# A change to a kernel

A Trainium2 kernel in raw Bass. Each change is traced through the code before it is run; then its result is given, and at the end why.

## The inputs

From the reference program:

~~~python
D_MODEL = 1024
BATCH = 1
SEQ = 256
DEPTH = 1
CHUNK = 64
MIX_WIDTH = D_MODEL
ATT_WIDTH = D_MODEL // 2
HD = 64
N_Q = ATT_WIDTH // HD
N_KV = 2
GROUP = N_Q // N_KV
ML_WIDTH = MIX_WIDTH - ATT_WIDTH
ML_H = 4
ML_D = ML_WIDTH // ML_H
CONV_W = 4
ROPE_THETA = 10000.0
ATT_Q_W = N_Q * HD
ATT_KV_W = N_KV * HD
IN_SIZES = (ATT_Q_W, ATT_KV_W, ATT_KV_W, ML_WIDTH, ML_WIDTH, ML_WIDTH, ML_WIDTH, ML_H, ML_H)
IN_WIDTH = ATT_Q_W + 2 * ATT_KV_W + 4 * ML_WIDTH + 2 * ML_H
N_MEM = 256
MEM_HEADS = 4
MEM_HD = D_MODEL // MEM_HEADS
N_EXPERTS = 32
TOP_K = 4
D_FF = D_MODEL
SWIGLU_LIMIT = 7.0
SWIGLU_ALPHA = 1.702
MOE_BLOCK = 256
DEEPNORM_ALPHA = (2.0 * DEPTH) ** 0.25
DEEPNORM_BETA = (8.0 * DEPTH) ** -0.25
LN_EPS = 1e-5
kernel_name = 'hybrid_swa_mlstm_moe_encoder_layer'
_drawn_inputs = setup_inputs
def setup_inputs(seed: int = 0) -> dict:
    key = jax.random.key(seed)
    ks = iter(jax.random.split(key, 32))
    nrm = lambda shape: jax.random.normal(next(ks), shape, jnp.float32)
    L = DEPTH
    beta = DEEPNORM_BETA
    col_scale = np.concatenate([
        np.ones(ATT_Q_W + ATT_KV_W), np.full(ATT_KV_W, beta),
        np.ones(2 * ML_WIDTH), np.full(ML_WIDTH, beta), np.ones(ML_WIDTH + 2 * ML_H)]).astype(np.float32)
    return {
        'x': nrm((BATCH, SEQ, D_MODEL)),
        'mem': nrm((BATCH, N_MEM, D_MODEL)),
        'w_in': nrm((L, D_MODEL, IN_WIDTH)) * (D_MODEL ** -0.5) * jnp.asarray(col_scale),
        'conv_w': nrm((L, CONV_W, 2 * ML_WIDTH)) * (CONV_W ** -0.5),
        'conv_b': 0.02 * nrm((L, 2 * ML_WIDTH)),
        'attn_sinks': 0.5 * nrm((L, N_Q)),
        'b_igate': 0.1 * nrm((L, ML_H)),
        'b_fgate': jnp.linspace(3.0, 6.0, ML_H)[None, :] + 0.1 * nrm((L, ML_H)),
        'mlstm_norm_w': 1.0 + 0.02 * nrm((L, ML_WIDTH)),
        'w_out': nrm((L, MIX_WIDTH, D_MODEL)) * (MIX_WIDTH ** -0.5) * beta,
        'ln1_g': 1.0 + 0.02 * nrm((L, D_MODEL)),
        'ln1_b': 0.02 * nrm((L, D_MODEL)),
        'w_cq': nrm((L, D_MODEL, D_MODEL)) * (D_MODEL ** -0.5),
        'w_ck': nrm((L, D_MODEL, D_MODEL)) * (D_MODEL ** -0.5),
        'w_cv': nrm((L, D_MODEL, D_MODEL)) * (D_MODEL ** -0.5) * beta,
        'w_co': nrm((L, D_MODEL, D_MODEL)) * (D_MODEL ** -0.5) * beta,
        'ln2_g': 1.0 + 0.02 * nrm((L, D_MODEL)),
        'ln2_b': 0.02 * nrm((L, D_MODEL)),
        'w_router': nrm((L, D_MODEL, N_EXPERTS)) * (D_MODEL ** -0.5),
        'b_router': 0.01 * nrm((L, N_EXPERTS)),
        'w_gu': nrm((L, N_EXPERTS, D_MODEL, 2 * D_FF)) * (D_MODEL ** -0.5) * beta,
        'b_gu': 0.02 * nrm((L, N_EXPERTS, 2 * D_FF)),
        'w_down': nrm((L, N_EXPERTS, D_FF, D_MODEL)) * (D_FF ** -0.5) * beta,
        'b_down': 0.02 * nrm((L, N_EXPERTS, D_MODEL)),
        'ln3_g': 1.0 + 0.02 * nrm((L, D_MODEL)),
        'ln3_b': 0.02 * nrm((L, D_MODEL)),
    }
def setup_inputs(seed=0):
    import zlib
    import numpy as np
    out = dict(_drawn_inputs(seed))
    spreads = {}
    factors = {'conv_b': 8.0,
     'attn_sinks': 56.068,
     'b_igate': 64.0,
     'mlstm_norm_w': 23.522,
     'b_router': 7.414,
     'b_gu': 8.0,
     'b_down': 6.277,
     'ln3_g': 8.03,
     'ln3_b': 7.986}
    for name, (base, spread) in spreads.items():
        noise = np.random.default_rng([zlib.crc32(name.encode()), seed]).standard_normal(out[name].shape)
        drawn = base * np.exp(spread * noise) if base else spread * noise
        out[name] = __import__('jax').numpy.asarray(drawn.astype(out[name].dtype))
    for name, factor in factors.items():
        out[name] = (out[name] * factor).astype(out[name].dtype)
    return out
~~~

## The kernel

This version passes the check below. Parts that the changes do not touch are left out, as marked.

~~~python
from contextlib import ExitStack
import concourse.bass as bass
from concourse import mybir
F32 = mybir.dt.float32
BF16 = mybir.dt.bfloat16
I32 = mybir.dt.int32
U32 = mybir.dt.uint32
ALU = mybir.AluOpType
ACT = mybir.ActivationFunctionType
AX_X = mybir.AxisListType.X
P = 128
D = 1024
SEQ = 256
TT = SEQ // P
KT = D // P
CHUNK = 64
NCHUNK = SEQ // CHUNK
HD = 64
N_Q = 8
N_KV = 2
GROUP = N_Q // N_KV
ML_W = 512
ML_H = 4
CONV_W = 4
N_MEM = 256
MEM_H = 4
MEM_HD = D // MEM_H
N_EXP = 32
TOP_K = 4
D_FF = 1024
LIMIT = 7.0
SWIGLU_ALPHA = 1.702
DEEPNORM_ALPHA = 2.0 ** 0.25
LN_EPS = 1e-5
BIG = 1.0e30
C_AQ, C_AK, C_AV, C_MQ, C_MK, C_MV, C_MO, C_GATE = 0, 512, 640, 768, 1280, 1792, 2304, 2816
SLOTS = 32
GROUPS = P // SLOTS
Q = D // GROUPS
MAX_PASSES = N_EXP + (SEQ * TOP_K) // (SLOTS + 1)
EXP_CHUNKS = 6
UNROLL = 2
LOOPS = N_EXP // UNROLL
SLOT = 4096
RING = 12
FRONT_SLOTS = 6
PIECES = ["mq", "mk", "mo", "mv", "akav", "aq", "ck0", "ck1", "wo0", "wo1", "cv0", "cv1", "cq0", "cq1", "co0", "co1"]
RING_ORDER = [6, 7, 4, 5, 0, 1, 10, 9, 8, 2, 3, 11]
E_TRI, E_ROT, E_COS, E_SIN, E_NEG, E_POS, E_PAR = 0, 128, 256, 512, 768, 896, 1024
E_W = 1024 + 8 + 8 + ML_W
L_ID, L_STRICT, L_IOTA, L_ESTRICT, L_EINCL, L_ROWS, L_W = 0, 128, 256, 320, 352, 384, 640
def front_slot(piece):
    n = PIECES.index(piece)
    return n % FRONT_SLOTS, n // FRONT_SLOTS + 1
def layer_program(nc, x, xT, memT, w_in, conv_p, early, early_par, late, w_out, ln_p, w_cq, w_ck, w_cv, w_co,
                  w_router, b_router, w_gu, b_gu, w_down, b_down, out):
    with ExitStack() as ctx:
        def sb(name, shape, dt=F32):
            return ctx.enter_context(nc.sbuf_tensor(name, shape, dt))
        def sem(name):
            return ctx.enter_context(nc.semaphore(name))
# ... lines 62 to 65 left out
        router_w = sb("router_w", [P, KT, N_EXP])
        brow = sb("brow", [P, N_EXP])
        convp = sb("convp", [P, 8, CONV_W + 1])
        gate_w = sb("gate_w", [P, KT, 8])
        bgu3 = sb("bgu3", [P, 2 * D_FF], BF16)
        sm = sb("sm", [P, 400])
        wk = sb("wk", [P, 3424])
        psum = [ctx.enter_context(nc.psum_tensor(f"bank{i}", [P, 512], F32)) for i in range(8)]
        def slot_words(i):
            return ring[:, i * SLOT:(i + 1) * SLOT]
# ... lines 76 to 83 left out
        xk = S11[:, 0:half].rearrange("p (k t) -> p k t", k=KT)
# ... lines 85 to 92 left out
        av = ebuf[:, 1536:2048].rearrange("p (c d) -> p c d", c=4)
# ... lines 94 to 103 left out
        akT = S7[:, 3080:3080 + CHUNK + SEQ]
# ... lines 105 to 154 left out
        gi = sm[:, 0:16].rearrange("p (t g) -> p t g", t=TT)
        gneg = sm[:, 16:24].rearrange("p (t h) -> p t h", t=TT)
        gln = sm[:, 24:32].rearrange("p (t h) -> p t h", t=TT)
# ... lines 158 to 178 left out
        epsc = sm[:, 298:299]
        slot_landed = [sem(f"slot_landed{i}") for i in range(RING)]
        mixer_done = sem("mixer_done")
        x_landed, xT_landed, memT_landed = sem("x_landed"), sem("xT_landed"), sem("memT_landed")
        early_landed, par_landed, late_landed = sem("early_landed"), sem("par_landed"), sem("late_landed")
        conv_landed, gatew_landed, bgu_landed = sem("conv_landed"), sem("gatew_landed"), sem("bgu_landed")
        router_landed, bdown_landed = sem("router_landed"), sem("bdown_landed")
        ln_landed = [sem(f"ln{i}_landed") for i in range(1, 4)]
        zero_done = sem("zero_done")
        pair_ready = [sem("pair_ready0"), sem("pair_ready1")]
        gates_ready, cum_ready, logf_ready = sem("gates_ready"), sem("cum_ready"), sem("logf_ready")
        exp1, ln1s = sem("exp1"), sem("ln1s")
        diag_ready, crow_ready, mdiag_ready, mrow_ready = sem("diag_ready"), sem("crow_ready"), sem("mdiag_ready"), sem("mrow_ready")
        decay_ready, sraw_ready, wts_ready, num_ready = sem("decay_ready"), sem("sraw_ready"), sem("wts_ready"), sem("num_ready")
# ... lines 193 to 210 left out
        dve_step, act_step, pool_step = sem("dve_step"), sem("act_step"), sem("pool_step")
        stored, final_ready = sem("stored"), sem("final_ready")
        def columns(w, c0, n):
            return w[:, c0:c0 + n].rearrange("(k p) n -> p k n", p=P)
        def slot_view(s, n):
            return slot_words(s)[:, 0:KT * n].rearrange("p (k n) -> p k n", k=KT)
        SOURCE = {"mq": (w_in, C_MQ, 512), "mk": (w_in, C_MK, 512), "mo": (w_in, C_MO, 512), "mv": (w_in, C_MV, 512),
                  "akav": (w_in, C_AK, 256), "aq": (w_in, C_AQ, 512)}
        for nm, w in (("ck", w_ck), ("wo", w_out), ("cv", w_cv), ("cq", w_cq), ("co", w_co)):
            for i in range(2):
                SOURCE[f"{nm}{i}"] = (w, 512 * i, 512)
        gu_rows = w_gu.rearrange("e (c p j) n -> e c p (j n)", p=P, j=2)
        down_rows = w_down.rearrange("e (c g p b) n -> e c p g (b n)", p=P, c=2, b=2)
        front_loads = [len(range(s, len(PIECES), FRONT_SLOTS)) if s < FRONT_SLOTS else 0 for s in range(RING)]
        UNITS = ["mq", "mk", "mo", "mv", "akav", "aq", "rotq", "rotk", "ck0", "ck1", "hmT", "pv", "wo0", "wo1",
                 "cv0", "cv1", "x1T0", "x1T1", "cq0", "cq1", "oT0", "oT1", "co_t0", "co_t1", "x2T0", "x2T1", "logit"]
        PAIR_COUNT = {u: (i % 2, i // 2 + 1) for i, u in enumerate(UNITS)}
        TAKES = {u: {"mq": 4, "mk": 4, "rotk": 1, "logit": 1}.get(u, 2) for u in UNITS}
        taken = {u: sem(f"taken_{u}") for u in UNITS}
        def unit_banks(u):
            p_ = PAIR_COUNT[u][0]
            return psum[2 * p_], psum[2 * p_ + 1]
        def wait_unit(eng, u):
            eng.wait_ge(pair_ready[PAIR_COUNT[u][0]], PAIR_COUNT[u][1])
        def wait_piece_used(eng, piece):
            wait_unit(eng, "co_t1" if piece in ("co0", "co1") else piece)
        def wait_taken(eng, u):
            eng.wait_ge(taken[u], TAKES[u])
        block = ctx.enter_context(nc.Block())
        @block.sync
        def _(sp):
            sp.dma_start(gate_w[:], columns(w_in, C_GATE, 8)).then_inc(gatew_landed, 16)
            sp.dma_start(xk, xT.rearrange("(k p) t -> p k t", p=P)).then_inc(xT_landed, 16)
            for n, piece in enumerate(PIECES):
                if n >= FRONT_SLOTS:
                    wait_piece_used(sp, PIECES[n - FRONT_SLOTS])
                w, c0, width = SOURCE[piece]
                s, _ = front_slot(piece)
                sp.dma_start(slot_view(s, width), columns(w, c0, width)).then_inc(slot_landed[s], 16)
                if n == 3:
                    sp.dma_start(memT_sb, memT.rearrange("(k p) t -> p k t", p=P)).then_inc(memT_landed, 16)
            def load_chunk(e, c, n):
                s = RING_ORDER[n % RING]
                if c < 4:
                    src = gu_rows[e, c] if isinstance(e, int) else gu_rows[bass.ds(e, 1), c].rearrange("o p n -> (o p) n")
                    dst = slot_words(s)
                else:
                    src = down_rows[e, c - 4] if isinstance(e, int) else down_rows[bass.ds(e, 1), c - 4].rearrange("o p g n -> (o p) g n")
                    dst = slot_words(s).rearrange("p (g n) -> p g n", g=2)
                sp.dma_start(dst, src).then_inc(slot_landed[s], 16)
            for n in range(UNROLL * EXP_CHUNKS):
                s = RING_ORDER[n % RING]
                e, c = divmod(n, EXP_CHUNKS)
                if n < RING:
                    if s < FRONT_SLOTS:
                        wait_piece_used(sp, PIECES[max(i for i in range(len(PIECES)) if i % FRONT_SLOTS == s)])
                    elif s < 8:
                        sp.wait_ge(mixer_done, 1)
                    elif s == 8:
                        wait_unit(sp, "oT1")
                    elif s == 9:
                        sp.wait_ge(cpT_ready, MEM_H)
                    elif s == 10:
                        sp.wait_ge(cs_ready, MEM_H)
                    else:
                        wait_unit(sp, "logit")
                load_chunk(e, c, n)
            def load_later(e0, chunks):
                before = [divmod(n + UNROLL * EXP_CHUNKS - RING, EXP_CHUNKS) for n in range(chunks)]
                passes_till = {pu: sp.value_load(cum_i[0:1, bass.ds(e0 + (pu - UNROLL), 1)], min_val=1, max_val=MAX_PASSES)
                               for pu in sorted({pu for pu, _ in before})}
                for n, (pu, pc_) in enumerate(before):
                    sp.wait_ge(chunk_used[pc_], passes_till[pu])
                    sp.nop(nofuse=True)
                    load_chunk(e0 + n // EXP_CHUNKS, n % EXP_CHUNKS, n)
            sp.wait_ge(tables_ready, 1)
            with sp.Fori(1, LOOPS) as it:
                load_later(it * UNROLL, UNROLL * EXP_CHUNKS)
            sp.wait_ge(chunk_used[0], sp.value_load(cum_i[0:1, N_EXP - UNROLL:N_EXP - UNROLL + 1], min_val=1, max_val=MAX_PASSES))
            sp.dma_start(ln3p, ln_p[2:3].to_broadcast([P, 2 * D])).then_inc(ln_landed[2], 16)
            for t in range(TT):
                sp.wait_ge(final_ready, t + 1)
                sp.dma_start(out[t * P:(t + 1) * P, :], res[:, t, :]).then_inc(stored, 16)
            sp.wait_ge(stored, 16 * TT)
        @block.gpsimd
        def _(pool):
            steps_done = [0]
            def link(ins):
                steps_done[0] += 1
                ins.then_inc(pool_step, 1)
                pool.wait_ge(pool_step, steps_done[0])
            nc.gpsimd.memset(av[0:CHUNK, 0, :], 0.0)
            nc.gpsimd.memset(akT[:, 0:CHUNK], 0.0)
            nc.gpsimd.memset(ones[:], 1.0)
            nc.gpsimd.memset(epsc, LN_EPS)
            nc.gpsimd.memset(mv1[:, :, :, P:P + 1], 1.0)
            nc.gpsimd.memset(bgu_raw, 0.0).then_inc(zero_done, 1)
            pool.wait_ge(bgu_landed, 48)
            link(nc.gpsimd.tensor_copy(bgu3[:], bgu_raw))
            link(nc.gpsimd.tensor_tensor(bgu_rest, bgu_raw, bgu3[:], ALU.subtract))
            nc.gpsimd.tensor_copy(bgu3[N_EXP:2 * N_EXP, :], bgu_rest[N_EXP:2 * N_EXP, :])
            low = slice(2 * N_EXP, P)
            link(nc.gpsimd.tensor_copy(bgu3[low, :], bgu_rest[low, :]))
            link(nc.gpsimd.tensor_tensor(bgu_raw[low, :], bgu_rest[low, :], bgu3[low, :], ALU.subtract))
            nc.gpsimd.tensor_copy(bgu3[low, :], bgu_raw[low, :]).then_inc(bgu_split, 1)
        @block.tensor
        def _(pe):
            mm = nc.tensor.matmul
            def open_unit(u):
                i = UNITS.index(u)
                if i > 1:
                    wait_taken(pe, UNITS[i - 2])
                return unit_banks(u)
            def close_unit(u, ins):
                ins.then_inc(pair_ready[PAIR_COUNT[u][0]], 1)
            def landed(piece):
                s, n = front_slot(piece)
                pe.wait_ge(slot_landed[s], 16 * n)
                return slot_view(s, SOURCE[piece][2])
            def project_T(u, rhs):
                banks = open_unit(u)
                w = landed(u)
                for m in range(4):
                    for k in range(KT):
                        ins = mm(banks[m // 2][:, (m % 2) * 256:(m % 2) * 256 + 256], w[:, k, m * P:(m + 1) * P], rhs[:, k, :],
                                 start=k == 0, stop=k == KT - 1)
                    if m == 3:
                        close_unit(u, ins)
                return ins
            def project(u, lhs, order=range(KT), late=None):
                banks = open_unit(u)
                w = landed(u)
                for t in range(TT):
                    for n, k in enumerate(order):
                        if late and t == 0 and n == KT // 2:
                            wait_taken(pe, late)
                        ins = mm(banks[t][:], lhs[:, k, t * P:(t + 1) * P], w[:, k, :], start=n == 0, stop=n == KT - 1)
                close_unit(u, ins)
            pe.wait_ge(xT_landed, 16)
            pe.wait_ge(gatew_landed, 16)
            pe.wait_ge(zero_done, 1)
            for t in range(TT):
                for k in range(KT):
                    ins = mm(psum[4][:, 8 * t:8 * t + 8], xk[:, k, t * P:(t + 1) * P], gate_w[:, k, :], start=k == 0, stop=k == KT - 1)
            ins.then_inc(gates_ready, 1)
            project_T("mq", xk)
            pe.wait_ge(logf_ready, 1)
            pe.wait_ge(early_landed, 16)
            mm(psum[4][:, 16:20], tri, logf[:, 0, :], start=True, stop=True)
            mm(psum[4][:, 20:24], ones[:], logf[:, 0, :], start=True, stop=False)
            mm(psum[4][:, 20:24], tri, logf[:, 1, :], start=False, stop=True).then_inc(cum_ready, 1)
            project_T("mk", xk)
            pe.wait_ge(late_landed, 16)
# ... lines 364 to 366 left out
            def v4(b):
                return psum[b][:].rearrange("p (h s) -> p h s", h=ML_H)
# ... lines 369 to 378 left out
            mm(v4(7), ones[:], diag[:, 1], start=True, stop=False)
            mm(v4(7), ident, pmask4, start=False, stop=True).then_inc(mrow_ready, 1)
            project("mv", xk)
            b0, b1 = open_unit("akav")
            w = landed("akav")
            for k in range(KT):
                mm(b0[:, 0:SEQ], w[:, k, 0:P], xk[:, k, :], start=k == 0, stop=k == KT - 1)
            for t in range(TT):
                for k in range(KT):
                    ins = mm(b1[:, t * P:(t + 1) * P], xk[:, k, t * P:(t + 1) * P], w[:, k, P:2 * P], start=k == 0, stop=k == KT - 1)
            close_unit("akav", ins)
            pe.wait_ge(qk_ready, 2)
            pe.wait_ge(decay_ready, 12)
            for b, (s, t) in enumerate(((0, 0), (0, 1), (1, 1))):
# ... lines 393 to 396 left out
            pe.wait_ge(wts_ready, 3)
            wait_taken(pe, "mv")
            for t in range(TT):
                for h in range(ML_H):
# ... lines 401 to 406 left out
            ins.then_inc(num_ready, 1)
            wait_taken(pe, "aq")
            b = open_unit("rotq")
            for m in range(4):
                ins = mm(b[m // 2][:, (m % 2) * 256:(m % 2) * 256 + 256], rot, aqT[:, m, :], start=True, stop=True)
            close_unit("rotq", ins)
            wait_taken(pe, "akav")
            b = open_unit("rotk")
            close_unit("rotk", mm(b[0][:, 0:SEQ], rot, akT[:, CHUNK:], start=True, stop=True))
            pe.wait_ge(memT_landed, 16)
            project_T("ck0", memT_sb)
            pe.wait_ge(rope_ready, 2)
# ... lines 419 to 455 left out
            def transpose_rows(u, t, done):
                pe.wait_ge(normed, done + t + 1)
                b = open_unit(u)
                for k in range(KT):
                    ins = nc.tensor.transpose(b[k // 4][:, (k % 4) * P:(k % 4) * P + P], res[:, t, k * P:(k + 1) * P], ident)
                close_unit(u, ins)
# ... lines 462 to 503 left out
            def keep_warm(n):
                for _ in range(n):
                    mm(psum[7][:, 0:SEQ], ident, late_c[:, 0:SEQ], start=True, stop=True)
# ... lines 507 to 541 left out
            def strip(bank, g):
                return psum[bank][SLOTS * g:SLOTS * g + SLOTS, :]
            def gather():
                for t in range(TT):
                    for g in range(GROUPS):
                        ins = mm(strip(6, g)[:, 0:Q], hot[:, t, :], res[:, t, Q * g:Q * g + Q],
                                 start=t == 0, stop=t == 1, skip_group_check=True)
                ins.then_inc(gath_done, 1)
            def transpose_gathered():
                for b in range(2):
                    ins = nc.tensor.transpose(psum[5][:, b * P:(b + 1) * P], xrows.rearrange("p (q b) -> p b q", b=2)[:, b, :], ident)
                ins.then_inc(xgT_done, 1)
            def scatter(end=False):
                for t in range(TT):
                    for d in range(2):
                        r = slice(64 * d, 64 * d + 64)
                        ins = mm(psum[2 * t + d][:], scatT[r, t * P:(t + 1) * P], ysb[r, :], start=False, stop=end,
                                 skip_group_check=True)
                        if end:
                            ins.then_inc(scattered, 1)
# ... lines 562 to 572 left out
                def chunk(c):
                    n = u * EXP_CHUNKS + c
                    s = RING_ORDER[n % RING]
                    turn = n // RING + 1
                    pe.wait_ge(slot_landed[s], it * (16 * UNROLL * EXP_CHUNKS // RING) + 16 * (front_loads[s] + turn))
                    return slot_words(s)
# ... lines 579 to 582 left out
                def gate_and_up(cols, g):
                    return cols.rearrange("p (h n) -> p h n", h=2)[:, :, Q * g:Q * g + Q]
                def hidden(g):
                    return strip(4, g).rearrange("p (h n) -> p h n", h=2)
# ... lines 587 to 621 left out
            def all_passes(it, u):
                n_passes = pe.value_load(npass_i[0:1, bass.ds(it * UNROLL + u, 1)], min_val=1, max_val=SEQ // SLOTS)
                with pe.Fori(0, n_passes):
                    expert_pass(it, u)
# ... lines 626 to 635 left out
        def _(act_e):
            steps_done = [0]
            af = nc.scalar.activation
            def link(ins):
                steps_done[0] += 1
                ins.then_inc(act_step, 1)
                act_e.wait_ge(act_step, steps_done[0])
            act_e.dma_start(early_c[:, E_PAR:E_W], early_par.rearrange("(o n) -> o n", o=1).to_broadcast([P, E_W - E_PAR])).then_inc(par_landed, 16)
            act_e.dma_start(early_c[:, 0:E_PAR], early).then_inc(early_landed, 16)
            act_e.dma_start(convp[:], conv_p).then_inc(conv_landed, 16)
            act_e.dma_start(late_c[:], late).then_inc(late_landed, 16)
            act_e.wait_ge(zero_done, 1)
            for i in range(3):
                act_e.dma_start(bgu_raw[N_EXP * i:N_EXP * (i + 1), :], b_gu).then_inc(bgu_landed, 16)
            act_e.dma_start(res[:], x.rearrange("(t p) n -> p t n", p=P)).then_inc(x_landed, 16)
            act_e.dma_start(router_w[:], w_router.rearrange("(k p) n -> p k n", p=P)).then_inc(router_landed, 16)
            act_e.dma_start(brow[:], b_router.rearrange("(o n) -> o n", o=1).to_broadcast([P, N_EXP])).then_inc(router_landed, 16)
            act_e.dma_start(lnp, ln_p[0:1].to_broadcast([P, 2 * D])).then_inc(ln_landed[0], 16)
            act_e.dma_start(bdown, b_down).then_inc(bdown_landed, 16)
            EXP_LN = "natural_log_exp_and_others"
            nc.scalar.preload_act_table_set(EXP_LN)
            act_e.wait_ge(exp1, 1)
            link(af(gneg, gneg, ACT.Exp))
            af(gln, gneg, ACT.Ln, bias=1.0).then_inc(ln1s, 1)
            wait_taken(act_e, "mq")
            af(sigq[:, 0:4], mqT, ACT.Sigmoid).then_inc(sig_ready, 1)
            wait_taken(act_e, "mk")
            af(sigq[:, 4:8], mkT, ACT.Sigmoid).then_inc(sig_ready, 1)
            wait_unit(act_e, "mo")
            for t in range(TT):
                af(sigo[:, t, :], unit_banks("mo")[t][:], ACT.Sigmoid).then_inc(taken["mo"], 1)
            act_e.wait_ge(mrow_ready, 1)
            nc.scalar.preload_act_table_set(EXP_LN)
            for b, s in enumerate((0, 0, 1)):
                for h in range(ML_H):
                    af(decay[:, b, h, :], psum[5 + b][:, h * P:(h + 1) * P], ACT.Exp, bias=csrc[:, s, h:h + 1], scale=-1.0).then_inc(decay_ready, 1)
            act_e.wait_ge(fm_ready, 1)
            af(dmin, fm, ACT.Exp, scale=-1.0).then_inc(dmin_ready, 1)
            wait_unit(act_e, "mv")
            for t in range(TT):
                af(mv1[:, t, :, 0:P], unit_banks("mv")[t][:].rearrange("p (h d) -> p h d", h=ML_H), ACT.Copy).then_inc(taken["mv"], 1)
            wait_unit(act_e, "akav")
            vals = unit_banks("akav")[1][:, 0:2 * P].rearrange("p (t d) -> p t d", t=TT)
            af(av[:, 1, :], vals[:, 0, :], ACT.Copy)
            af(av[:, 3, :], vals[:, 1, :], ACT.Copy)
            af(av[CHUNK:P, 0, :], vals[0:CHUNK, 0, :], ACT.Copy)
            af(av[0:CHUNK, 2, :], vals[CHUNK:P, 0, :], ACT.Copy)
            af(av[CHUNK:P, 2, :], vals[0:CHUNK, 1, :], ACT.Copy).then_inc(taken["akav"], 1)
            def take_T(u, dst, which=(0, 1)):
                wait_unit(act_e, u)
                for i in which:
                    af(dst[:, 2 * i:2 * i + 2, :], unit_banks(u)[i][:].rearrange("p (m t) -> p m t", m=2), ACT.Copy).then_inc(taken[u], 1)
            take_T("aq", aqT)
            act_e.wait_ge(bgu_split, 1)
# ... lines 690 to 696 left out
            link(af(lnt[:, 0:8], hag[:, :, 1], ACT.Ln, bias=epsc))
            af(hrs, lnt[:, 0:8], ACT.Exp, scale=-0.5).then_inc(hln_ready, 1)
            for t in range(TT):
                act_e.wait_ge(pmax_ready, t + 1)
                af(prob[:, t], prob[:, t], ACT.Exp).then_inc(pexp_ready, 1)
                af(asnk[:, t], asnk[:, t], ACT.Exp).then_inc(pexp_ready, 1)
            take_T("ck1", memK[:, 4:8])
            for t in range(TT):
                act_e.wait_ge(pT_ready, t + 1)
                for i in range(2):
                    af(probT[:, t, 4 * i:4 * i + 4, :], psum[4 + 2 * t + i][:].rearrange("p (h q) -> p h q", h=4), ACT.Copy).then_inc(pT_read, 1)
            take_T("pv", tT[:, 0:4])
            def take_rows(u, i):
                wait_unit(act_e, u)
                for t in range(TT):
                    af(memV[:, t, 512 * i:512 * i + 512], unit_banks(u)[t][:], ACT.Copy).then_inc(taken[u], 1)
            def rstd(first, t):
                act_e.wait_ge(var_ready, first + t + 1)
                link(af(lnt[:, 8 + t:9 + t], lag[:, t, 1:2], ACT.Ln, bias=epsc))
                af(lrs[:, t:t + 1], lnt[:, 8 + t:9 + t], ACT.Exp, scale=-0.5).then_inc(lnlog_ready, 1)
            def take_transposed(u, t, halves):
                wait_unit(act_e, u)
                for i in halves:
                    af(tT[:, 4 * i:4 * i + 4, t * P:(t + 1) * P], unit_banks(u)[i][:].rearrange("p (k t) -> p k t", k=4), ACT.Copy).then_inc(taken[u], 1)
# ... lines 721 to 750 left out
            act_e.wait_ge(gath_done, 1)
            af(xrows, psum[6][:, 0:Q], ACT.Copy).then_inc(xrows_ready, 1)
            act_e.wait_ge(xgT_done, 1)
            af(wk[:, 0:2 * P], psum[5][:, 0:2 * P], ACT.Copy).then_inc(xg_ready, 1)
            act_e.wait_ge(tables_ready, 1)
            total = act_e.value_load(cum_i[0:1, N_EXP - 1:N_EXP], min_val=1, max_val=MAX_PASSES)
            nc.scalar.preload_act_table(ACT.Sigmoid)
            with act_e.Fori(0, total) as j:
                act_e.wait_ge(gcl_ready, j + 1)
                af(sgm, gcl, ACT.Sigmoid, scale=SWIGLU_ALPHA).then_inc(sgm_ready, 1)
                act_e.wait_ge(scT_done, j + 1)
                af(scatT, psum[7][:, 0:SEQ], ACT.Copy).then_inc(scT_ready, 1)
                act_e.wait_ge(gath_done, j + 2)
                af(xrows, psum[6][:, 0:Q], ACT.Copy).then_inc(xrows_ready, 1)
                act_e.wait_ge(xgT_done, j + 2)
                af(wk[:, 0:2 * P], psum[5][:, 0:2 * P], ACT.Copy).then_inc(xg_ready, 1)
                act_e.wait_ge(chunk_used[5], j + 1)
                af(ysb, psum[7][:], ACT.Copy).then_inc(y_ready, 1)
            nc.scalar.preload_act_table_set(EXP_LN)
            rstd(2 * TT, 0)
            rstd(2 * TT, 1)
        @block.vector
        def _(dve):
            steps_done = [0]
            v = nc.vector
            def link(ins):
                steps_done[0] += 1
                ins.then_inc(dve_step, 1)
                dve.wait_ge(dve_step, steps_done[0])
            def bc(ap, shape):
                return ap.to_broadcast(shape)
            dve.wait_ge(par_landed, 16)
            dve.wait_ge(gates_ready, 1)
            link(v.tensor_tensor(gi, psum[4][:, 0:16].rearrange("p (t g) -> p t g", t=TT),
                                 bc(bgate.rearrange("p (o g) -> p o g", o=1), [P, TT, 8]), ALU.add))
            link(v.tensor_scalar(gneg, gi[:, :, 4:8], -1.0, None, ALU.mult))
            v.tensor_tensor(gneg, gneg, gi[:, :, 4:8], ALU.min).then_inc(exp1, 1)
            dve.wait_ge(ln1s, 1)
            v.scalar_tensor_tensor(out=logf, in0=gi[:, :, 4:8], scalar=0.0, in1=gln, op0=ALU.min, op1=ALU.subtract).then_inc(logf_ready, 1)
            def conv(u, dst, m0):
                dve.wait_ge(conv_landed, 16)
                wait_unit(dve, u)
                src = [unit_banks(u)[m // 2][:, (m % 2) * 256:(m % 2) * 256 + 256] for m in range(4)]
                base = steps_done[0]
                for back in range(CONV_W):
                    for m in range(4):
                        tap = convp[:, m0 + m, CONV_W - 1 - back:CONV_W - back]
                        if back:
                            dve.wait_ge(dve_step, base + 4 * (back - 1) + m + 1)
                            ins = v.scalar_tensor_tensor(out=dst[:, m, back:], in0=src[m][:, 0:SEQ - back], scalar=tap,
                                                         in1=dst[:, m, back:], op0=ALU.mult, op1=ALU.add)
                        else:
                            ins = v.tensor_scalar(dst[:, m, :], src[m], tap, convp[:, m0 + m, CONV_W:CONV_W + 1], ALU.mult, ALU.add)
                        if back < CONV_W - 1:
                            ins.then_inc(dve_step, 1)
                            steps_done[0] += 1
                        else:
                            ins.then_inc(taken[u], 1)
            conv("mq", mqT, 0)
            dve.wait_ge(late_landed, 16)
            dve.wait_ge(cum_ready, 1)
            link(v.tensor_copy(cumf, psum[4][:, 16:24].rearrange("p (t h) -> p t h", t=TT)))
            link(v.tensor_tensor(csrc, gi[:, :, 0:4], cumf, ALU.subtract))
            idb = bc(ident.rearrange("p (o s) -> p o s", o=1), [P, ML_H, P])
            def diagonals(values, ready):
                for t in range(TT):
                    v.tensor_tensor(diag[:, t], idb, bc(values[:, t].rearrange("p (h o) -> p h o", o=1), [P, ML_H, P]), ALU.mult).then_inc(ready, 1)
# ... lines 818 to 827 left out
            for i, (dst) in enumerate((mqT, mkT)):
                dve.wait_ge(sig_ready, i + 1)
                v.tensor_tensor(dst, dst, sigq[:, 4 * i:4 * i + 4], ALU.mult).then_inc(qk_ready, 1)
            wait_taken(dve, "mo")
            for t in range(TT):
                ins = v.tensor_tensor(sigo[:, t, :], sigo[:, t, :], normw, ALU.mult)
            link(ins)
            wait_unit(dve, "akav")
            v.tensor_copy(akT[:, CHUNK:], unit_banks("akav")[0][:, 0:SEQ]).then_inc(taken["akav"], 1)
            dve.wait_ge(sraw_ready, 1)
            for b in range(3):
                v.scalar_tensor_tensor(out=decay[:, b], in0=psum[5 + b][:].rearrange("p (h t) -> p h t", h=ML_H), scalar=float(P) ** -0.5,
# ... lines 840 to 848 left out
            def scale_numerators(t):
                for h in range(ML_H):
                    v.tensor_scalar(hm[:, t, h, :], psum[4 + 2 * t + h // 2][:, (h % 2) * 129:(h % 2) * 129 + P], den[:, t, h:h + 1], None,
                                    ALU.mult).then_inc(num_read, 1)
            scale_numerators(0)
            cos2 = bc(cosT.rearrange("p (o t) -> p o t", o=1), [P, 2, SEQ])
            sin2 = bc(sinT.rearrange("p (o t) -> p o t", o=1), [P, 2, SEQ])
            wait_unit(dve, "rotq")
            for i in range(2):
                v.tensor_tensor(qrot[:, 2 * i:2 * i + 2], unit_banks("rotq")[i][:].rearrange("p (m t) -> p m t", m=2), sin2, ALU.mult).then_inc(taken["rotq"], 1)
            scale_numerators(1)
            wait_unit(dve, "rotk")
            v.tensor_tensor(akrot, unit_banks("rotk")[0][:, 0:SEQ], sinT, ALU.mult).then_inc(taken["rotk"], 1)
            for i in range(2):
                v.tensor_tensor(aqT[:, 2 * i:2 * i + 2], aqT[:, 2 * i:2 * i + 2], cos2, ALU.mult)
            link(v.tensor_tensor(akT[:, CHUNK:], akT[:, CHUNK:], cosT, ALU.mult))
            wait_taken(dve, "rotq")
            wait_taken(dve, "rotk")
            v.tensor_tensor(aqT, aqT, qrot, ALU.add).then_inc(rope_ready, 1)
            v.tensor_tensor(akT[:, CHUNK:], akT[:, CHUNK:], akrot, ALU.add).then_inc(rope_ready, 1)
# ... lines 869 to 876 left out
            def newton(y, var, n, tmp):
                link(v.tensor_tensor(tmp, y, y, ALU.mult))
                link(v.scalar_tensor_tensor(out=tmp, in0=var, scalar=epsc, in1=tmp, op0=ALU.add, op1=ALU.mult))
                link(v.tensor_scalar(tmp, tmp, -0.5, 1.5, ALU.mult, ALU.add))
                return v.tensor_tensor(y, y, tmp, ALU.mult)
            def window_softmax(t):
                dve.wait_ge(sco_read, 2 * t + 2)
                if t == 0:
                    link(v.memset(prob[0:CHUNK, 0, :, 0:CHUNK], -BIG))
                link(v.reduce_max(amax[:, t], prob[:, t], AX_X))
                link(v.tensor_tensor(amax[:, t], amax[:, t], sinks, ALU.max))
                v.tensor_tensor(asnk[:, t], sinks, amax[:, t], ALU.subtract)
                v.tensor_tensor(prob[:, t], prob[:, t], bc(amax[:, t].rearrange("p (h o) -> p h o", o=1), [P, N_Q, P]), ALU.subtract).then_inc(pmax_ready, 1)
# ... lines 890 to 907 left out
                v.tensor_copy(tT[:, 4 + 2 * i:6 + 2 * i, :], unit_banks("hmT")[i][:].rearrange("p (m t) -> p m t", m=2)).then_inc(taken["hmT"], 1)
            wait_unit(dve, "pv")
            v.memset(nwt[:, 15:16], 0.0).then_inc(mixer_done, 1)
            def statistics(t):
                for i in range(2):
                    ins = v.bn_stats(lst[:, t, i, :], res[:, t, 512 * i:512 * i + 512])
                link(ins)
                v.bn_aggr(lag[:, t, :], lst[:, t].rearrange("p c s -> p (c s)")).then_inc(var_ready, 1)
            def normalise(t, first, ready):
                dve.wait_ge(ln_landed[first // TT], 16)
                par = (lnp, lnp, ln3p)[first // TT]
                dve.wait_ge(var_ready, first + t + 1)
                link(v.scalar_tensor_tensor(out=res[:, t, :], in0=res[:, t, :], scalar=lag[:, t, 0:1], in1=par[:, 0:D], op0=ALU.subtract, op1=ALU.mult))
                dve.wait_ge(lnlog_ready, first + t + 1)
                link(newton(lrs[:, t:t + 1], lag[:, t, 1:2], 1, nwt[:, 8 + t:9 + t]))
                v.scalar_tensor_tensor(out=res[:, t, :], in0=res[:, t, :], scalar=lrs[:, t:t + 1], in1=par[:, D:2 * D], op0=ALU.mult,
                                       op1=ALU.add).then_inc(ready, 1)
            def add_to_residual(t, i, bank):
                c = slice(512 * i, 512 * i + 512)
                return v.scalar_tensor_tensor(out=res[:, t, c], in0=res[:, t, c], scalar=DEEPNORM_ALPHA, in1=bank[:], op0=ALU.mult, op1=ALU.add)
            def take_transposed(u, t):
                wait_unit(dve, u)
                v.tensor_copy(tT[:, 0:4, t * P:(t + 1) * P], unit_banks(u)[0][:].rearrange("p (k t) -> p k t", k=4)).then_inc(taken[u], 1)
# ... lines 931 to 1009 left out
            def mark_tokens(chain):
                chain(v.tensor_tensor(eqf, bc(iota.rearrange("p (o s) -> p o s", o=1), [P, 8, SLOTS]), bc(rel.rearrange("p (j o) -> p j o", o=1), [P, 8, SLOTS]),
                                      ALU.is_equal))
                v.tensor_scalar(rel, rel, -float(SLOTS), None, ALU.add)
                for t in range(TT):
                    ins = v.reduce_sum(hot[:, t, :], eq[:, t].rearrange("p k s -> p s k"), AX_X)
                ins.then_inc(hot_ready, 1)
            def mark_gates(chain, marked):
                dve.wait_ge(hot_ready, marked)
                chain(v.tensor_tensor(eqf, eqf, bc(gate.rearrange("p (j o) -> p j o", o=1), [P, 8, SLOTS]), ALU.mult))
                for t in range(TT):
                    ins = v.reduce_sum(hotg1[:, t, :], eq[:, t].rearrange("p k s -> p s k"), AX_X)
                chain(ins)
                for t in range(TT):
                    v.tensor_copy(hotg[:, t], bc(hotg1[:, t:t + 1, :], [P, GROUPS, SLOTS]))
                chain(v.tensor_scalar(began, first, 0.0, None, ALU.is_le))
                v.scalar_tensor_tensor(out=osel, in0=last, scalar=0.0, in1=began, op0=ALU.is_gt, op1=ALU.mult).then_inc(hotg_ready, 1)
                v.tensor_scalar(first, first, -1.0, None, ALU.add)
                chain(v.tensor_scalar(last, last, -1.0, None, ALU.add))
# ... lines 1029 to 1035 left out
            STEPS = 7
# ... lines 1037 to 1039 left out
                def chain(ins):
                    count[0] += 1
                    ins.then_inc(dve_step, 1)
                    dve.wait_ge(dve_step, j * STEPS + (loop_base + count[0]))
# ... lines 1044 to 1057 left out
            def link(ins):
                tail[0] += 1
                ins.then_inc(tail_step, 1)
                dve.wait_ge(tail_step, tail[0])
# ... lines 1062 to 1069 left out
def tables():
    import numpy as np
    f = np.float32
    inv = (f(1.0) / (f(10000.0) ** (np.arange(0, HD, 2, dtype=f) / f(HD)))).astype(f)
    ang = np.arange(SEQ, dtype=f)[:, None] * inv[None, :]
    ang = np.concatenate([ang, ang], axis=-1).T
    i = np.arange(P)
    early = np.zeros((P, E_PAR), f)
    early[:, E_TRI:E_TRI + P] = i[:, None] <= i[None, :]
    rot = np.zeros((P, P), f)
    for d in range(P):
        if d % HD < HD // 2:
            rot[d + HD // 2, d] = -1.0
        else:
            rot[d - HD // 2, d] = 1.0
    early[:, E_ROT:E_ROT + P] = rot
    early[:, E_COS:E_COS + SEQ] = np.cos(np.concatenate([ang, ang], axis=0))
    early[:, E_SIN:E_SIN + SEQ] = np.sin(np.concatenate([ang, ang], axis=0))
    early[:, E_NEG:E_NEG + P] = np.where(i[None, :] > i[:, None], -BIG, 0.0)
    early[:, E_POS:E_POS + P] = np.where(i[:, None] > i[None, :], BIG, 0.0)
    late = np.zeros((P, L_W), f)
    late[:, L_ID:L_ID + P] = np.eye(P)
    late[:, L_STRICT:L_STRICT + P] = i[:, None] < i[None, :]
    late[:, L_IOTA:L_IOTA + SLOTS] = np.arange(SLOTS)
    e = np.arange(N_EXP)
    late[:N_EXP, L_ESTRICT:L_ESTRICT + N_EXP] = e[:, None] < e[None, :]
    late[:N_EXP, L_EINCL:L_EINCL + N_EXP] = e[:, None] <= e[None, :]
    late[:N_EXP, L_ROWS:L_ROWS + P] = e[:, None] < np.tile(e, 4)[None, :]
    late[:N_EXP, L_ROWS + P:L_ROWS + 2 * P] = e[:, None] <= np.tile(e, 4)[None, :]
    return early, late
def kernel(x, mem, w_in, conv_w, conv_b, attn_sinks, b_igate, b_fgate, mlstm_norm_w, w_out, ln1_g, ln1_b, w_cq, w_ck, w_cv, w_co,
# ... lines 1101 to 1104 left out
    early, late = tables()
    lay = np.ascontiguousarray
    conv = np.concatenate([conv_w[0], conv_b], axis=0)
    aq = w_in[0][:, :C_AK].reshape(D, N_KV, GROUP, HD).transpose(0, 2, 1, 3).reshape(D, C_AK)
    w_in = np.concatenate([aq, w_in[0][:, C_AK:]], axis=1)
    arrays = {
        "x": lay(x[0]), "xT": lay(x[0].T), "memT": lay(mem[0].T), "w_in": lay(w_in),
        "conv_p": lay(conv.reshape(CONV_W + 1, 8, P).transpose(2, 1, 0)),
        "early": early,
        "early_par": np.concatenate([attn_sinks[0], b_igate[0], b_fgate[0], mlstm_norm_w[0]]),
# ... lines 1115 to 1122 left out
    args = [nc.dram_tensor(n, a.shape, mybir.dt.from_np(a.dtype), kind="ExternalInput").ap() for n, a in arrays.items()]
    args.append(nc.dram_tensor("out", (SEQ, D), F32, kind="ExternalOutput").ap())
# ... lines 1125 to 1128 left out
~~~

## The check

Each version is built for the chip and then run in the instruction-level simulator with its race detector on. The run must end, and the outputs must be finite and agree with the reference within bounds. A version can fail by a data race, a semaphore race, a deadlock, NaN or inf, wrong values, a read of memory that it has not written, or a refusal by the build. The simulator fills memory that was never written with NaN and refuses most reads of bytes that still belong to an earlier tile.

## Change 1, to the kernel above

~~~diff
--- before.py
+++ after.py
@@ -33,7 +33,11 @@
 DEEPNORM_ALPHA = 2.0 ** 0.25
 LN_EPS = 1e-5
 BIG = 1.0e30
-C_AQ, C_AK, C_AV, C_MQ, C_MK, C_MV, C_MO, C_GATE = 0, 512, 640, 768, 1280, 1792, 2304, 2816
+C_AQ, C_AK, C_MQ, C_MK, C_MV, C_MO, C_GATE = 0, 512, 768, 1280, 1792, 2304, 2816
+VG = 136
+KV_W = P + VG
+HEAD = 4
+HEAD_K = KT // HEAD
 SLOTS = 32
 GROUPS = P // SLOTS
 Q = D // GROUPS
@@ -44,15 +48,15 @@
 SLOT = 4096
 RING = 12
 FRONT_SLOTS = 6
-PIECES = ["mq", "mk", "mo", "mv", "akav", "aq", "ck0", "ck1", "wo0", "wo1", "cv0", "cv1", "cq0", "cq1", "co0", "co1"]
+PIECES = ["akav", "mq", "mk", "mo", "mv", "aq", "ck0", "ck1", "wo0", "wo1", "cv0", "cv1", "cq0", "cq1", "co0", "co1"]
 RING_ORDER = [6, 7, 4, 5, 0, 1, 10, 9, 8, 2, 3, 11]
 E_TRI, E_ROT, E_COS, E_SIN, E_NEG, E_POS, E_PAR = 0, 128, 256, 512, 768, 896, 1024
 E_W = 1024 + 8 + 8 + ML_W
 L_ID, L_STRICT, L_IOTA, L_ESTRICT, L_EINCL, L_ROWS, L_W = 0, 128, 256, 320, 352, 384, 640
 def front_slot(piece):
     n = PIECES.index(piece)
-    return n % FRONT_SLOTS, n // FRONT_SLOTS + 1
-def layer_program(nc, x, xT, memT, w_in, conv_p, early, early_par, late, w_out, ln_p, w_cq, w_ck, w_cv, w_co,
+    return n % FRONT_SLOTS, n // FRONT_SLOTS + (n % FRONT_SLOTS > 0)
+def layer_program(nc, x, xT, memT, w_kv, w_in, conv_p, early, early_par, late, w_out, ln_p, w_cq, w_ck, w_cv, w_co,
                   w_router, b_router, w_gu, b_gu, w_down, b_down, out):
     with ExitStack() as ctx:
         def sb(name, shape, dt=F32):
@@ -66,7 +70,6 @@
         router_w = sb("router_w", [P, KT, N_EXP])
         brow = sb("brow", [P, N_EXP])
         convp = sb("convp", [P, 8, CONV_W + 1])
-        gate_w = sb("gate_w", [P, KT, 8])
         bgu3 = sb("bgu3", [P, 2 * D_FF], BF16)
         sm = sb("sm", [P, 400])
         wk = sb("wk", [P, 3424])
@@ -179,14 +182,15 @@
         epsc = sm[:, 298:299]
         slot_landed = [sem(f"slot_landed{i}") for i in range(RING)]
         mixer_done = sem("mixer_done")
-        x_landed, xT_landed, memT_landed = sem("x_landed"), sem("xT_landed"), sem("memT_landed")
+        x_landed, memT_landed = sem("x_landed"), sem("memT_landed")
+        head_landed = [sem(f"head_landed{i}") for i in range(HEAD)]
         early_landed, par_landed, late_landed = sem("early_landed"), sem("par_landed"), sem("late_landed")
-        conv_landed, gatew_landed, bgu_landed = sem("conv_landed"), sem("gatew_landed"), sem("bgu_landed")
+        conv_landed, bgu_landed = sem("conv_landed"), sem("bgu_landed")
         router_landed, bdown_landed = sem("router_landed"), sem("bdown_landed")
         ln_landed = [sem(f"ln{i}_landed") for i in range(1, 4)]
         zero_done = sem("zero_done")
         pair_ready = [sem("pair_ready0"), sem("pair_ready1")]
-        gates_ready, cum_ready, logf_ready = sem("gates_ready"), sem("cum_ready"), sem("logf_ready")
+        cum_ready, logf_ready = sem("cum_ready"), sem("logf_ready")
         exp1, ln1s = sem("exp1"), sem("ln1s")
         diag_ready, crow_ready, mdiag_ready, mrow_ready = sem("diag_ready"), sem("crow_ready"), sem("mdiag_ready"), sem("mrow_ready")
         decay_ready, sraw_ready, wts_ready, num_ready = sem("decay_ready"), sem("sraw_ready"), sem("wts_ready"), sem("num_ready")
@@ -215,14 +219,14 @@
         def slot_view(s, n):
             return slot_words(s)[:, 0:KT * n].rearrange("p (k n) -> p k n", k=KT)
         SOURCE = {"mq": (w_in, C_MQ, 512), "mk": (w_in, C_MK, 512), "mo": (w_in, C_MO, 512), "mv": (w_in, C_MV, 512),
-                  "akav": (w_in, C_AK, 256), "aq": (w_in, C_AQ, 512)}
+                  "aq": (w_in, C_AQ, 512)}
         for nm, w in (("ck", w_ck), ("wo", w_out), ("cv", w_cv), ("cq", w_cq), ("co", w_co)):
             for i in range(2):
                 SOURCE[f"{nm}{i}"] = (w, 512 * i, 512)
         gu_rows = w_gu.rearrange("e (c p j) n -> e c p (j n)", p=P, j=2)
         down_rows = w_down.rearrange("e (c g p b) n -> e c p g (b n)", p=P, c=2, b=2)
-        front_loads = [len(range(s, len(PIECES), FRONT_SLOTS)) if s < FRONT_SLOTS else 0 for s in range(RING)]
-        UNITS = ["mq", "mk", "mo", "mv", "akav", "aq", "rotq", "rotk", "ck0", "ck1", "hmT", "pv", "wo0", "wo1",
+        front_loads = [len(range(s, len(PIECES), FRONT_SLOTS)) - (s == 0) if s < FRONT_SLOTS else 0 for s in range(RING)]
+        UNITS = ["akav", "mq", "mk", "mo", "mv", "aq", "rotq", "rotk", "ck0", "ck1", "hmT", "pv", "wo0", "wo1",
                  "cv0", "cv1", "x1T0", "x1T1", "cq0", "cq1", "oT0", "oT1", "co_t0", "co_t1", "x2T0", "x2T1", "logit"]
         PAIR_COUNT = {u: (i % 2, i // 2 + 1) for i, u in enumerate(UNITS)}
         TAKES = {u: {"mq": 4, "mk": 4, "rotk": 1, "logit": 1}.get(u, 2) for u in UNITS}
@@ -239,9 +243,14 @@
         block = ctx.enter_context(nc.Block())
         @block.sync
         def _(sp):
-            sp.dma_start(gate_w[:], columns(w_in, C_GATE, 8)).then_inc(gatew_landed, 16)
-            sp.dma_start(xk, xT.rearrange("(k p) t -> p k t", p=P)).then_inc(xT_landed, 16)
+            kv_w = slot_view(0, KV_W)
+            for i in range(HEAD):
+                kk = slice(HEAD_K * i, HEAD_K * i + HEAD_K)
+                sp.dma_start(xk[:, kk, :], xT[:, kk, :]).then_inc(head_landed[i], 16)
+                sp.dma_start(kv_w[:, kk, :], w_kv[:, kk, :]).then_inc(head_landed[i], 16)
             for n, piece in enumerate(PIECES):
+                if n == 0:
+                    continue
                 if n >= FRONT_SLOTS:
                     wait_piece_used(sp, PIECES[n - FRONT_SLOTS])
                 w, c0, width = SOURCE[piece]
@@ -346,13 +355,17 @@
                             wait_taken(pe, late)
                         ins = mm(banks[t][:], lhs[:, k, t * P:(t + 1) * P], w[:, k, :], start=n == 0, stop=n == KT - 1)
                 close_unit(u, ins)
-            pe.wait_ge(xT_landed, 16)
-            pe.wait_ge(gatew_landed, 16)
+            b0, b1 = open_unit("akav")
+            w = slot_view(0, KV_W)
+            for k in range(KT):
+                if k % HEAD_K == 0:
+                    pe.wait_ge(head_landed[k // HEAD_K], 32)
+                mm(b0[:, 0:SEQ], w[:, k, 0:P], xk[:, k, :], start=k == 0, stop=k == KT - 1)
+                for t in range(TT):
+                    ins = mm(b1[:, VG * t:VG * t + VG], xk[:, k, t * P:(t + 1) * P], w[:, k, P:KV_W], start=k == 0 and t == 0, stop=k == KT - 1,
+                             skip_group_check=True)
+            close_unit("akav", ins)
             pe.wait_ge(zero_done, 1)
-            for t in range(TT):
-                for k in range(KT):
-                    ins = mm(psum[4][:, 8 * t:8 * t + 8], xk[:, k, t * P:(t + 1) * P], gate_w[:, k, :], start=k == 0, stop=k == KT - 1)
-            ins.then_inc(gates_ready, 1)
             project_T("mq", xk)
             pe.wait_ge(logf_ready, 1)
             pe.wait_ge(early_landed, 16)
@@ -379,14 +392,6 @@
             mm(v4(7), ones[:], diag[:, 1], start=True, stop=False)
             mm(v4(7), ident, pmask4, start=False, stop=True).then_inc(mrow_ready, 1)
             project("mv", xk)
-            b0, b1 = open_unit("akav")
-            w = landed("akav")
-            for k in range(KT):
-                mm(b0[:, 0:SEQ], w[:, k, 0:P], xk[:, k, :], start=k == 0, stop=k == KT - 1)
-            for t in range(TT):
-                for k in range(KT):
-                    ins = mm(b1[:, t * P:(t + 1) * P], xk[:, k, t * P:(t + 1) * P], w[:, k, P:2 * P], start=k == 0, stop=k == KT - 1)
-            close_unit("akav", ins)
             pe.wait_ge(qk_ready, 2)
             pe.wait_ge(decay_ready, 12)
             for b, (s, t) in enumerate(((0, 0), (0, 1), (1, 1))):
@@ -640,11 +645,20 @@
                 steps_done[0] += 1
                 ins.then_inc(act_step, 1)
                 act_e.wait_ge(act_step, steps_done[0])
+            act_e.dma_start(convp[:], conv_p).then_inc(conv_landed, 16)
+            act_e.wait_ge(head_landed[HEAD - 1], 32)
             act_e.dma_start(early_c[:, E_PAR:E_W], early_par.rearrange("(o n) -> o n", o=1).to_broadcast([P, E_W - E_PAR])).then_inc(par_landed, 16)
+            act_e.wait_ge(zero_done, 1)
+            wait_unit(act_e, "akav")
+            vals = unit_banks("akav")[1][:, 0:TT * VG].rearrange("p (t d) -> p t d", t=TT)[:, :, 0:P]
+            af(av[:, 1, :], vals[:, 0, :], ACT.Copy)
+            af(av[:, 3, :], vals[:, 1, :], ACT.Copy)
+            af(av[CHUNK:P, 0, :], vals[0:CHUNK, 0, :], ACT.Copy)
+            af(av[0:CHUNK, 2, :], vals[CHUNK:P, 0, :], ACT.Copy)
+            af(av[CHUNK:P, 2, :], vals[0:CHUNK, 1, :], ACT.Copy).then_inc(taken["akav"], 1)
+            act_e.wait_ge(slot_landed[front_slot("mq")[0]], 16)
             act_e.dma_start(early_c[:, 0:E_PAR], early).then_inc(early_landed, 16)
-            act_e.dma_start(convp[:], conv_p).then_inc(conv_landed, 16)
             act_e.dma_start(late_c[:], late).then_inc(late_landed, 16)
-            act_e.wait_ge(zero_done, 1)
             for i in range(3):
                 act_e.dma_start(bgu_raw[N_EXP * i:N_EXP * (i + 1), :], b_gu).then_inc(bgu_landed, 16)
             act_e.dma_start(res[:], x.rearrange("(t p) n -> p t n", p=P)).then_inc(x_landed, 16)
@@ -674,13 +688,6 @@
             wait_unit(act_e, "mv")
             for t in range(TT):
                 af(mv1[:, t, :, 0:P], unit_banks("mv")[t][:].rearrange("p (h d) -> p h d", h=ML_H), ACT.Copy).then_inc(taken["mv"], 1)
-            wait_unit(act_e, "akav")
-            vals = unit_banks("akav")[1][:, 0:2 * P].rearrange("p (t d) -> p t d", t=TT)
-            af(av[:, 1, :], vals[:, 0, :], ACT.Copy)
-            af(av[:, 3, :], vals[:, 1, :], ACT.Copy)
-            af(av[CHUNK:P, 0, :], vals[0:CHUNK, 0, :], ACT.Copy)
-            af(av[0:CHUNK, 2, :], vals[CHUNK:P, 0, :], ACT.Copy)
-            af(av[CHUNK:P, 2, :], vals[0:CHUNK, 1, :], ACT.Copy).then_inc(taken["akav"], 1)
             def take_T(u, dst, which=(0, 1)):
                 wait_unit(act_e, u)
                 for i in which:
@@ -780,11 +787,13 @@
             def bc(ap, shape):
                 return ap.to_broadcast(shape)
             dve.wait_ge(par_landed, 16)
-            dve.wait_ge(gates_ready, 1)
-            link(v.tensor_tensor(gi, psum[4][:, 0:16].rearrange("p (t g) -> p t g", t=TT),
+            wait_unit(dve, "akav")
+            link(v.tensor_tensor(gi, unit_banks("akav")[1][:, 0:TT * VG].rearrange("p (t g) -> p t g", t=TT)[:, :, P:VG],
                                  bc(bgate.rearrange("p (o g) -> p o g", o=1), [P, TT, 8]), ALU.add))
             link(v.tensor_scalar(gneg, gi[:, :, 4:8], -1.0, None, ALU.mult))
             v.tensor_tensor(gneg, gneg, gi[:, :, 4:8], ALU.min).then_inc(exp1, 1)
+            dve.wait_ge(zero_done, 1)
+            v.tensor_copy(akT[:, CHUNK:], unit_banks("akav")[0][:, 0:SEQ]).then_inc(taken["akav"], 1)
             dve.wait_ge(ln1s, 1)
             v.scalar_tensor_tensor(out=logf, in0=gi[:, :, 4:8], scalar=0.0, in1=gln, op0=ALU.min, op1=ALU.subtract).then_inc(logf_ready, 1)
             def conv(u, dst, m0):
@@ -832,8 +841,6 @@
             for t in range(TT):
                 ins = v.tensor_tensor(sigo[:, t, :], sigo[:, t, :], normw, ALU.mult)
             link(ins)
-            wait_unit(dve, "akav")
-            v.tensor_copy(akT[:, CHUNK:], unit_banks("akav")[0][:, 0:SEQ]).then_inc(taken["akav"], 1)
             dve.wait_ge(sraw_ready, 1)
             for b in range(3):
                 v.scalar_tensor_tensor(out=decay[:, b], in0=psum[5 + b][:].rearrange("p (h t) -> p h t", h=ML_H), scalar=float(P) ** -0.5,
@@ -1105,10 +1112,13 @@
     early, late = tables()
     lay = np.ascontiguousarray
     conv = np.concatenate([conv_w[0], conv_b], axis=0)
+    def rows_by_partition(a):
+        return lay(a.reshape(KT, P, a.shape[1]).transpose(1, 0, 2))
+    w_kv = rows_by_partition(np.concatenate([w_in[0][:, C_AK:C_MQ], w_in[0][:, C_GATE:]], axis=1))
     aq = w_in[0][:, :C_AK].reshape(D, N_KV, GROUP, HD).transpose(0, 2, 1, 3).reshape(D, C_AK)
     w_in = np.concatenate([aq, w_in[0][:, C_AK:]], axis=1)
     arrays = {
-        "x": lay(x[0]), "xT": lay(x[0].T), "memT": lay(mem[0].T), "w_in": lay(w_in),
+        "x": lay(x[0]), "xT": rows_by_partition(x[0].T), "memT": lay(mem[0].T), "w_kv": w_kv, "w_in": lay(w_in),
         "conv_p": lay(conv.reshape(CONV_W + 1, 8, P).transpose(2, 1, 0)),
         "early": early,
         "early_par": np.concatenate([attn_sinks[0], b_igate[0], b_fgate[0], mlstm_norm_w[0]]),
~~~

### Trace

1. Hunks in order.
- Constants: `C_AV` goes; `VG`=136, `KV_W`=264, `HEAD`=4 and `HEAD_K`=2 come.
- `PIECES` and `UNITS` put "akav" first. `front_slot` and `front_loads` are recounted.
- `w_kv` becomes an input, and `gate_w` goes.
- Semaphores: `xT_landed`, `gatew_landed` and `gates_ready` go; four `head_landed` come.
- SP: eight head DMAs fill `xk` and slot 0; piece 0 is skipped.
- PE: akav runs first with the gates in its second bank; the `psum[4]` gate group goes.
- ACT: DMA order changes, and the `av` copies move up.
- DVE: `gi` comes from the akav bank, and the `akT` copy moves up.
- Host: `xT` and `w_kv` are laid out by partition.

2. Host shapes. Does `w_kv` match its view? `w_in[0][:, 512:768]` has 256 columns and `[:, 2816:]` has 8, so 264 = `KV_W`. `reshape(8,128,264).transpose(1,0,2)` gives [128,8,264], where row k*128+p goes to [p,k], as `columns` did. It is taken before `w_in` is rebound. `xT` becomes [128,8,256]. The dictionary order x, xT, memT, w_kv, w_in matches the signature. The call itself is in left-out lines.

3. Slot 0 view: 8*264 = 2112 words, under `SLOT` 4096. `kk` runs 0:2, 2:4, 4:6, 6:8, covering all eight k.

4. Semaphores of the head. Two DMAs raise `head_landed[i]`, 16 each. PE waits for 32 at k = 0, 2, 4, 6. The Trainium skill (DMA page) warns that intermediate values say nothing when DMAs share a semaphore; 32 is the full total and no third DMA adds to it. Closed.

5. Slot counts. mq n=1: slot 1, count 0+1 = 1. aq n=5: slot 5, count 1. ck0 n=6: slot 0, count 1+0 = 1, and it is indeed the first increment on `slot_landed[0]`. ck1 n=7: slot 1, count 2. cq0 n=12: slot 0, count 2. co1 n=15: slot 3, count 3. `front_loads` gives 2, 3, 3, 3, 2, 2: slot 0 sees ck0 and cq0, slot 1 sees mq, ck1, cq1. The expert `chunk` waits therefore start from true totals.

6. Slot reuse. ck0 overwrites slot 0 after `wait_piece_used(sp, "akav")`, `pair_ready[0]` >= 1, raised by the last akav matmul. ck1 waits for mq, (1,1). wo0 waits for mk (0,2), wo1 for mo (1,2), cv0 for mv (0,3), cv1 for aq (1,3). Matmuls complete in order, so each slot is free.

7. Unit order. The new pairs are akav in banks 0/1, mq 2/3, mk 0/1, mo 2/3, mv 0/1, aq 2/3. From index 6 on nothing moves. mk now waits for `taken["akav"]` >= 2, mo for mq (4), mv for mk (4), aq for mo (2), rotq for mv (2). The places where mo and aq are issued are in left-out lines; the printed calls akav, mq, mk, then mv agree with the order.

8. PSUM bits in bank 1. k=0, t=0 has `start` true and clears the whole bank's bits, then writes columns 0:136. k=0, t=1 has `start` false; columns 136:272 have clear bits, so it overwrites and sets. k=1 adds to both; k=7 stops both. No second start hits the bank while either half is open. Bank 0 has its own start at k=0, in another zero region. The total of 272 columns is below 512. Values are right, and both b1 matmuls carry `skip_group_check=True`.

9. Views. `vals` is [P,2,136] cut to 0:128: the AV columns. `gi` reads 128:136, the eight gate columns, through a [P,2,8] view, with one PSUM and one SBUF input. Legal.

10. Deadlock? ACT waits for `head_landed[3]`, then `zero_done`, then akav, then `slot_landed[1]` >= 16. SP issues the heads and mq with no wait; the Pool memsets wait for nothing; PE akav waits only for the heads. DVE waits for `par_landed`, issued by ACT before its akav wait. Then `exp1` goes to ACT, whose DMA issues ahead of its `exp1` wait block on none of DVE's later work. DVE waits for `ln1s` after raising `taken["akav"]`. PE waits for `logf_ready` before mk. No cycle. `slot_landed[1]` gets a second load only after mq is computed, so its wait at 16 is met by the mq DMA.

11. Initial writes. The Pool memsets `av[0:CHUNK, 0, :]` and `akT[:, 0:CHUNK]`; both engines wait for `zero_done` before writing their neighbours, and PE waits for it before reading `ones`. `bgu_raw` DMAs still follow ACT's `zero_done` wait. `early_c` columns up to `E_PAR` land later, but PE waits for `early_landed`. DVE meets them behind `cum_ready`.

12. Are `av` and `akT` now written over something live? `av` sits in `ebuf` 1536:2048 and `akT` in S7 3080:3416. Parts of both are memset at the start, so these areas were already reserved there. Other names over the same words are in left-out lines, so full disjointness stays unproved. PE reads `akT` for rotk after `wait_taken(pe, "akav")`.

13. Bank 1 readers. DVE reads it for `gi` and ACT reads it for `av`, both after `pair_ready[0]` >= 1, with no wait between them. Is that a fault? The bytes are only read, and the column sets differ, so there is no data dependence. The Trainium skill (PSUM page) does say that ACT and DVE reads in one bank and quadrant at the same time collide on the chip. The old code had ACT on bank 1 and DVE on bank 0. This is a real hazard for silicon; whether the check counts read against read is not shown. It stays open. mk's writes to banks 0/1 wait for both takers, and DVE's `gi` read precedes its increment through `link`.

14. ACT table: the first `ACT.Copy` runs before `preload_act_table_set`. The skill's ScalarE page says copy is in every set and that a pass puts a load before activations; the Sigmoid after EXP_LN already relies on such a load.

15. Old `psum[4][:, 0:16]` has no printed reader left, and columns 16:24 start their own groups. Space falls by `gate_w`. Semaphores grow by one.

16. Weighing. Counts, bits, layouts and waits close. The riskiest access with a closing line is the interleaved accumulation in bank 1, closed by `start=k == 0 and t == 0`. Left over are the unordered ACT and DVE reads of that bank, a possible conflict report, and unseen aliases of `av` and `akT`. The forecast is a pass, with a bank conflict as the main alternative.

Verdict before the run: it passes the check (chance of passing: 73 in 100).

### Result

The version failed with a data race.

~~~text
PsumBankConflict: PSUM bank conflict (core 0): DVE READ(bank1) and the earlier Activation READ(bank1) both use PSUM bank 1, partitions 0-31, and nothing orders them: the earlier instruction is Activation instruction #7 and engine DVE is only synchronized with Activation instructions through #0.
Prior Instruction I-1291 : ACT Activation out=[dt.float32@ring_set+3182336:[[49152, 64], [1, 128]]] in=[dt.float32@bank1_set+136:[[512, 64], [1, 128]], 0, 1, 0] func=ActivationFunctionType.Copy  update:S[taken_akav]++1
Current Instruction I-1488 : DVE TensorTensor wait:S[pair_ready0]>=1 out=[dt.float32@sm_set:[[400, 128], [1, 16]]] in=[dt.float32@bank1_set+128:[[512, 128], [136, 2], [1, 8]], dt.float32@ring_set+44040:[[49152, 128], [0, 2], [1, 8]]] op=AluOpType.add  update:S[dve_step]++1
~~~

## Trying a fix

Step 13 left this open: DVE I-1488, the `gi` add at bank1+128, and Activation I-1291, the last `av` copy at bank1+136, have no order. The repair must supply one; a DVE wait for ACT's `taken["akav"]` suits, since ACT's `Exp` follows those copies anyway.

~~~diff
--- before.py
+++ after.py
@@ -789,4 +789,5 @@
             dve.wait_ge(par_landed, 16)
             wait_unit(dve, "akav")
+            dve.wait_ge(taken["akav"], 1)
             link(v.tensor_tensor(gi, unit_banks("akav")[1][:, 0:TT * VG].rearrange("p (t g) -> p t g", t=TT)[:, :, P:VG],
                                  bc(bgate.rearrange("p (o g) -> p o g", o=1), [P, TT, 8]), ALU.add))
~~~

Only ACT's last `av` copy can raise `taken["akav"]` to 1, because DVE's own increment follows the wait, so all five copies precede the `gi` read. ACT reaches them without needing DVE, hence no cycle, and PE still counts 2 before `mk`. The akT copy reads bank 0, which ACT does not touch. The main risk is a fault hidden so far, in left-out aliases of `av` or `akT`; a pass is likelier. Chance of passing: 82 in 100.

The patched version passed the check.

The run confirms that the added DVE wait closes the conflict and brings out no second fault; the patched version was not run on a chip. It is a cure: the `gi` add now follows ACT's last `av` copy. It gives up the overlap of the `gi` add and the `akT` copy with the `av` copies, though `akT` reads bank 0. Making ACT wait for `exp1` before its copies would be another place.

## Why change 1 failed

The deciding rule is the one that step 13 took from the PSUM page: two engines need an order for each bank and 32-partition quadrant, two readers included, whatever the columns.

Before the change `gi` read `psum[4]`, and for akav DVE read only bank 0, so ACT's copies had bank 1 to themselves.

A chip is exposed too: the same page measures `PSUM_COLLISION` and mostly wrong read data when two such reads overlap. Whether they overlap depends in part on when `par_landed` arrives; this was not run on a chip.

The trace in hindsight. Step 13 reached the exact pair and cited the right rule, then left it open because "whether the check counts read against read is not shown". Its remark that "the column sets differ, so there is no data dependence" is true and beside the point, since the rule ignores columns.

The printed waits already settled that an order was missing. Both engines wait for `pair_ready[0]`. ACT's `exp1` wait comes after the copies, and DVE's `ln1s` wait comes after the `gi` read, so neither orders the copies against that read. Step 16 then ranked a certain missing order, which breaks a rule of the chip, below a pass.

Step 12 infers from the early memsets that the areas of `av` and `akT` were already reserved, though it leaves full disjointness open. That reason is weak, though the pass of the patched version does not contradict it. The step also gives the end of `akT` as 3416, while `3080 + CHUNK + SEQ` is 3400. The recounts of slots, pair counts, columns and semaphores in steps 3, 5, 7, 8 and 15 hold.

To carry over. When a change packs two results into one PSUM bank, list every engine that reads the bank. A wait by each reader on the producer does not order ACT against VectorE, and where they share a bank and a 32-partition quadrant they need an order between them even for reads of disjoint columns.
